# A change to a kernel

A Trainium2 kernel in raw Bass. Each change is traced through the code before it is run; then its result is given, and at the end why.

## The inputs

From the reference program:

~~~python
D_MODEL = 1024
BATCH = 1
SEQ = 1024
DEPTH = 1
DEC_BATCH = 8
DEC_SEQ = 4
PAST_LEN = 256
PAGE_SIZE = 128
N_HEADS_A = D_MODEL // 256
HEAD_DIM_A = 128
WIDTH_A = N_HEADS_A * HEAD_DIM_A
CONV_W = 4
DELTA_CHUNK = 64
WINDOWS = (128, 512, 2048)
DILATIONS = (1, 4, 16)
N_GROUPS = 3
HEADS_PER_GROUP = D_MODEL // 256
HEAD_DIM_B = 64
N_HEADS_B = N_GROUPS * HEADS_PER_GROUP
WIDTH_B = N_HEADS_B * HEAD_DIM_B
WIDTH_B_OUT = HEADS_PER_GROUP * HEAD_DIM_B
Q_BLOCK = 128
D_FF = 4 * D_MODEL
IN_SPLITS = (3 * WIDTH_A, WIDTH_A, N_HEADS_A, N_HEADS_A, WIDTH_B, WIDTH_B, WIDTH_B, D_MODEL, D_MODEL)
N_IN = 3 * WIDTH_A + WIDTH_A + 2 * N_HEADS_A + 3 * WIDTH_B + 2 * D_MODEL
EPS = 1e-6
kernel_name = 'dilated_delta_hybrid_step'
_drawn_inputs = setup_inputs
def setup_inputs(seed: int = 0) -> dict:
    key = jax.random.key(seed)
    ks = jax.random.split(key, 20)
    f32 = jnp.float32
    def nrm(k, shape, s=1.0):
        return jax.random.normal(k, shape, f32) * s
    wl = [min(w, PAST_LEN) for w in WINDOWS]
    dt = jnp.exp(jax.random.uniform(ks[11], (DEPTH, N_HEADS_A), f32,
                                    float(np.log(1e-3)), float(np.log(1e-1))))
    return {
        'x_prompt': nrm(ks[0], (BATCH, SEQ, D_MODEL)),
        'x_sample': nrm(ks[1], (DEC_BATCH, DEC_SEQ, D_MODEL)),
        'cache_win0': nrm(ks[2], (DEPTH, DEC_BATCH, wl[0], 2, HEADS_PER_GROUP, HEAD_DIM_B)),
        'cache_win1': nrm(ks[3], (DEPTH, DEC_BATCH, wl[1], 2, HEADS_PER_GROUP, HEAD_DIM_B)),
        'cache_win2': nrm(ks[4], (DEPTH, DEC_BATCH, wl[2], 2, HEADS_PER_GROUP, HEAD_DIM_B)),
        'state_delta': nrm(ks[5], (DEPTH, DEC_BATCH, N_HEADS_A, HEAD_DIM_A, HEAD_DIM_A), 0.3),
        'state_conv': nrm(ks[6], (DEPTH, DEC_BATCH, CONV_W - 1, 3 * WIDTH_A)),
        'norm1': 1.0 + nrm(ks[7], (DEPTH, D_MODEL), 0.02),
        'w_in': nrm(ks[8], (DEPTH, D_MODEL, N_IN), D_MODEL ** -0.5),
        'conv_w': nrm(ks[9], (DEPTH, CONV_W, 3 * WIDTH_A), CONV_W ** -0.5),
        'a_log': jnp.log(jax.random.uniform(ks[10], (DEPTH, N_HEADS_A), f32, 1.0, 16.0)),
        'dt_bias': dt + jnp.log(-jnp.expm1(-dt)),
        'gnorm_a': 1.0 + nrm(ks[12], (DEPTH, HEAD_DIM_A), 0.02),
        'w_br_a': nrm(ks[13], (DEPTH, WIDTH_A, D_MODEL), WIDTH_A ** -0.5),
        'w_br_b': nrm(ks[14], (DEPTH, WIDTH_B_OUT, D_MODEL), WIDTH_B_OUT ** -0.5),
        'w_out': nrm(ks[15], (DEPTH, D_MODEL, D_MODEL), D_MODEL ** -0.5),
        'norm2': 1.0 + nrm(ks[16], (DEPTH, D_MODEL), 0.02),
        'w_up': nrm(ks[17], (DEPTH, D_MODEL, D_FF), D_MODEL ** -0.5),
        'w_down': nrm(ks[18], (DEPTH, D_FF, D_MODEL), D_FF ** -0.5),
        'final_norm': 1.0 + nrm(ks[19], (D_MODEL,), 0.02),
    }
def setup_inputs(seed=0):
    import zlib
    import numpy as np
    out = dict(_drawn_inputs(seed))
    spreads = {}
    factors = {'gnorm_a': 8.0, 'norm2': 3.264, 'final_norm': 2.848}
    for name, (base, spread) in spreads.items():
        noise = np.random.default_rng([zlib.crc32(name.encode()), seed]).standard_normal(out[name].shape)
        drawn = base * np.exp(spread * noise) if base else spread * noise
        out[name] = jnp.asarray(drawn.astype(out[name].dtype))
    for name, factor in factors.items():
        out[name] = (out[name] * factor).astype(out[name].dtype)
    return out
~~~

## The kernel

This version passes the check below. Parts that the changes do not touch are left out, as marked.

~~~python
from contextlib import ExitStack
import numpy as np
import concourse.bass as bass
from concourse import mybir
F32, F32R = mybir.dt.float32, mybir.dt.float32r
ALU, ACT, AX = mybir.AluOpType, mybir.ActivationFunctionType, mybir.AxisListType
P = 128
D, DFF = 1024, 4096
TP, NSEQ, TSEQ = 1024, 8, 4
TS = NSEQ * TSEQ
T = TP + TS
NG, TN = 3, (TP + NSEQ * TSEQ) // 3
KD = D // P
NH, HD = 4, 128
WA = NH * HD
NCH = TP // P
NT9 = NCH + 1
PAST = 256
WIN, DIL = (128, 512, 2048), (1, 4, 16)
NHB, HB = 4, 64
# ... lines 21 to 25 left out
EPS = 1e-6
# ... lines 27 to 77 left out
class Chain:
    def __init__(self, sem, lengths, name):
        self.sem, self.lengths, self.name, self.base, self.n = sem, lengths, name, 0, 0
    def link(self, eng, ins):
        self.n += 1
        ins.then_inc(self.sem, 1)
        eng.wait_ge(self.sem, self.base + self.n)
    def rounds(self, eng, name, times, body):
        key = f"{self.name} {name}"
        base, n = self.base, self.n
        with eng.Fori(0, times) as i:
            self.base, self.n = base + n + i * self.lengths.get(key, 0), 0
            body(i)
            per = self.n
        self.lengths[key] = per
        self.base, self.n = base, n + times * per
# ... lines 94 to 102 left out
N_AB, N_HEAD, N_ATT, N_GA, N_BR, N_OUT, N_MLP = 0, 1, 33, 49, 51, 59, 67
def build(nc, a, lengths):
    ctx = ExitStack()
    with ctx:
        def sb(name, shape, dt=F32, scope=None):
            return (scope or ctx).enter_context(nc.sbuf_tensor(name, shape, dt))
        S = {}
        def sem(name):
            if name not in S:
                S[name] = ctx.enter_context(nc.semaphore(name))
            return S[name]
# ... lines 114 to 118 left out
        oa_d = dram("oa_scratch", [NH, P, T])
# ... lines 120 to 122 left out
        hH, hL = sb("hH", [P, KD, T], F32R), sb("hL", [P, KD, T], F32R)
        Wraw = sb("Wraw", [P, 2, KD, P])
        WH, WL = sb("WH", [P, 2, KD, P], F32R), sb("WL", [P, 2, KD, P], F32R)
        ident, ones = sb("ident_sb", [P, P]), sb("ones", [P, 1])
        vec, vec_rows = sb("vec", [P, 25]), sb("vec_rows", [25, P])
        fill = sb("fill", [P, 2, TN])
        ssx, rx = sb("ssx", [P, 16]), sb("rx", [P, 16])
        NORM1, NORM2, FNORM, GNORM = 0, 8, 16, 24
        dense = [ctx.enter_context(nc.psum_tensor(f"dense{t}", [P, 512], F32)) for t in range(NG)]
        work = [ctx.enter_context(nc.psum_tensor(f"work{t}", [P, 512], F32)) for t in range(5)]
        w_in = a["w_in"][0].rearrange("(k p) n -> p k n", p=P)
        tiles9 = [(TN * g + P * k, P if k < 2 else TN - 2 * P) for g in range(NG) for k in range(3)]
        chV, chA, chG = (Chain(sem(n), lengths, n) for n in ("own_vector", "own_scalar", "own_pool"))
        V, A, G, PE = nc.vector, nc.scalar, nc.gpsimd, nc.tensor
# ... lines 137 to 143 left out
        def split_hi(act, n0, n, loads, k=KD):
# ... lines 145 to 148 left out
        def split_lo(pool, n0, n, k=KD):
            s = n0 % 2
            pool.wait_ge(sem("w_hi"), n + 1)
            G.tensor_tensor(WL[:, s, 0:k], Wraw[:, s, 0:k], WH[:, s, 0:k].bitcast(F32),
                            ALU.subtract).then_inc(sem("w_split"), 1)
        def product(n0, t, out, xH, xL, k0=0, nk=KD):
# ... lines 155 to 161 left out
        def job(pe, n0, n, t, xH=None, xL=None):
            if t == 0:
                pe.wait_ge(sem("w_split"), n + 3)
            pe.wait_ge(sem(f"d_free{t}"), n)
            product(n0, t, dense[t], hH if xH is None else xH, hL if xL is None else xL).then_inc(sem("d_done"), 1)
# ... lines 167 to 191 left out
        def done(eng, n, t):
            eng.wait_ge(sem("d_done"), 3 * n + t + 4)
# ... lines 194 to 210 left out
            sp.dma_start(ident[:], a["ident"]).then_inc(sem("consts"), 16)
# ... lines 212 to 226 left out
        def start_scalar(act):
            def square(m):
                n = tiles9[m][1]
                act.wait_ge(sem(f"x_in{m % 2}"), 16 * (m // 2 + 1 + (m == 8)))
                A.activation(junk[0:n, :], xt[0:n, m % 2], ACT.Square, accum_out=ssx[0:n, m:m + 1]).then_inc(sem("squares"), 1)
                act.wait_ge(sem("squares"), m + 1)
# ... lines 233 to 236 left out
            for m in range(9):
                c, n = tiles9[m]
                act.wait_ge(sem("mean"), m + 1)
                A.activation(rx[0:n, m:m + 1], rx[0:n, m:m + 1], ACT.Sqrt).then_inc(sem("root"), 1)
                if m < 8:
                    square(m + 1)
                for half in range(2):
                    act.wait_ge(sem("turned"), 2 * m + half + 1)
                    for k in range(4):
                        kk = 4 * half + k
                        ins = A.activation(hH[:, kk, c:c + n], work[2 * (m % 2) + half][:, k * P:k * P + n], ACT.Copy,
                                           scale=vec[:, NORM1 + kk:NORM1 + kk + 1])
                    ins.then_inc(sem("h_hi"), 1)
                if m == 0:
                    split_hi(act, N_AB, N_AB, 1)
        def start_vector(dve):
            def mean(m):
                n = tiles9[m][1]
                dve.wait_ge(sem("squares"), m + 1)
                V.tensor_scalar(rx[0:n, m:m + 1], ssx[0:n, m:m + 1], 1.0 / D, EPS, ALU.mult, ALU.add).then_inc(sem("mean"), 1)
# ... lines 257 to 259 left out
                dve.wait_ge(sem("root"), m + 1)
                chV.link(dve, V.reciprocal(rx[0:n, m:m + 1], rx[0:n, m:m + 1]))
                if m >= 2:
                    dve.wait_ge(sem("turned"), 2 * (m - 1))
# ... lines 264 to 267 left out
                    dve.wait_ge(sem("h_hi"), 2 * m + half + 1)
# ... lines 269 to 273 left out
                    ins.then_inc(sem("h_lo"), 1)
# ... lines 275 to 283 left out
                        pe.wait_ge(sem("h_lo"), 2 * (m - 2) + half + 1)
# ... lines 285 to 288 left out
                    ins.then_inc(sem("turned"), 1)
# ... lines 290 to 302 left out
        turned = sb("turned", [P, NT9, 3, P], F32, sc_d)
# ... lines 304 to 340 left out
        tokens = [(P * t, P) for t in range(NCH)] + [(TP, TS)]
# ... lines 342 to 349 left out
            pool.wait_ge(sem("h_lo"), 18)
# ... lines 351 to 407 left out
                pe.wait_ge(sem("h_lo"), 6 * (t + 1))
                job(pe, N_AB, N_AB, t)
            pe.wait_ge(sem("rows_ready"), 1)
            pe.wait_ge(sem("h_lo"), 18)
# ... lines 412 to 516 left out
            act.wait_ge(sem("mean"), NT9 + 2 * h + 1)
            A.activation(ssn[:], ssn[:], ACT.Sqrt).then_inc(sem("root"), 1)
# ... lines 519 to 559 left out
            act.wait_ge(sem("mean"), NT9 + 2 * h + 2)
            A.activation(osum[:], osum[:], ACT.Sqrt).then_inc(sem("root"), 1)
# ... lines 562 to 592 left out
        def head_vector(dve, h):
# ... lines 594 to 625 left out
            V.tensor_scalar(ssn[:], work[4][:, 0:2 * NT9], EPS, None, ALU.add).then_inc(sem("mean"), 1)
# ... lines 627 to 632 left out
            dve.wait_ge(sem("root"), NT9 + 2 * h + 1)
# ... lines 634 to 664 left out
            dve.sem_inc(sem("at_made"), 1)
# ... lines 666 to 669 left out
            V.tensor_tensor(small8[:, 1], at[0:TS, NCH, 0:TS], work[3][0:TS, 0:TS], ALU.subtract).then_inc(sem("s8_read"), 1)
# ... lines 671 to 676 left out
            for i in range(1, BLK):
                prod = p_sys[:, 0:i * i].rearrange("s (c j) -> s c j", j=i)
# ... lines 679 to 681 left out
            dve.sem_inc(sem("t_solved"), 1)
# ... lines 683 to 685 left out
            for s in range(3):
                for half in range(2):
# ... lines 688 to 692 left out
                    V.tensor_tensor(tt_all[:, r], tt_all[:, r], work[3][:].rearrange("p (t i) -> p t i", i=P), ALU.subtract).then_inc(sem("tt_set"), 1)
# ... lines 694 to 704 left out
            dve.sem_inc(sem("s_final"), 1)
# ... lines 706 to 712 left out
            dve.sem_inc(sem("s0_new"), 1)
            dve.wait_ge(sem("o_read"), NT9 * h + NT9)
            V.tensor_scalar(osum[:], osum[:], 1.0 / HD, EPS, ALU.mult, ALU.add).then_inc(sem("mean"), 1)
            dve.wait_ge(sem("root"), NT9 + 2 * h + 2)
# ... lines 717 to 725 left out
            dve.sem_inc(sem("oa_ready"), 1)
        def head_tensor(pe, h):
# ... lines 728 to 753 left out
            for t, (c, n) in enumerate(tokens):
                if t >= 2:
                    pe.wait_ge(sem("ev_v"), NT9 * h + t - 1)
                PE.transpose(work[t % 2][0:n, 0:P], qkv[:, 1, c:c + n], ident[:, :]).then_inc(sem("fwd"), 1)
# ... lines 758 to 760 left out
                PE.transpose(work[2 + t % 2][0:n, P:2 * P], qkv[:, 2, c:c + n], ident[:, :]).then_inc(sem("fwd"), 1)
# ... lines 762 to 779 left out
            PE.transpose(work[2][0:TS, 0:TS], at[0:TS, NCH, 0:TS], ident[0:TS, 0:TS]).then_inc(sem("s8"), 1)
# ... lines 781 to 859 left out
        def back(pe, h, t):
# ... lines 861 to 863 left out
            if t == 0:
                pe.wait_ge(sem("mean"), NT9 + 2 * h + 1)
# ... lines 866 to 872 left out
        def head_stored(sp):
            sp.wait_ge(sem("oa_stored"), 16 * NH + 1)
            sp.wait_ge(sem("s0_stored"), 16 * NH + 1)
            sp.wait_ge(sem("state_stored"), 16 * NH + 1)
            sp.wait_ge(sem("tails_stored"), 96 * NH + 1)
            sp.wait_ge(sem("cache_out"), 48 * NH)
            for s in range(2):
                sp.wait_ge(sem(f"stored{s}"), 16 * 6 * NH + 1)
# ... lines 881 to 929 left out
        def att_sync(sp, g, i, first=False):
# ... lines 931 to 936 left out
            sp.dma_start(bias_p[:], a["bias_p"][g][bass.ds(i, 1)].rearrange("o p e k -> p (o e) k")).then_inc(sem("bias_in"), 16)
            sp.wait_ge(sem("min_s"), it + 1)
            sp.dma_start(bias_s[:], a["bias_s"][g][bass.ds(i, 1)].rearrange("o p k -> (o p) k")).then_inc(sem("bias_in"), 16)
# ... lines 940 to 951 left out
            sp.dma_start(raw[:], qkv_d[bass.ds(nxt, 1)].rearrange("o x p t -> p (o x) t")).then_inc(sem("raw_in"), 16)
        def att_pool(pool, g, i):
# ... lines 954 to 957 left out
            G.tensor_tensor(q_own[:], aq[:, 0:2, TP:T].rearrange("p (o e) t -> p o e t", o=1).to_broadcast([P, NSEQ + 1, 2, TS]), own_q[:], ALU.mult).then_inc(sem("q_own"), 1)
            for j in range(NFILL[g]):
                split_lo(pool, FILL0[g] + j, FILL0[g] + j + 2 + NFILL[g] * i)
        def att_scalar(act, g, i):
# ... lines 962 to 965 left out
            for dst, src, scale in ((2, 1, 1.0), (3, 2, 1.0), (0, 0, q_scale[:, 0:1]), (1, 0, q_scale[:, 1:2])):
                A.activation(aq[:, dst], raw[:, src], ACT.Copy, scale=scale).then_inc(sem("aq_set"), 1)
            act.wait_ge(sem("kv_stored"), before(KV_DMAS, g, i) + 1)
            act.wait_ge(sem("kvs_stored"), 256 * it + 1)
            for n in range(NCH):
                act.wait_ge(sem("kv_done"), NCH * it + n + 1)
                A.activation(kvt[:, n], work[4][:, 0:2 * P].rearrange("p (s d) -> p s d", s=2), ACT.Copy).then_inc(sem("kv_read"), 1)
                act.wait_ge(sem("mins"), NCH * it + n + 2)
                w = 2 * P if is_wide(g, n) else P
                for e in range(2):
                    ins = A.activation(prob[:, n % 2, e, 0:w], prob[:, n % 2, e, 0:w], ACT.Exp, scale=-1.0, bias=att[:, n, e, HB + 1:HB + 2],
                                       accum_out=att[:, n, e, HB:HB + 1])
# ... lines 978 to 991 left out
            A.activation(kvs[:], work[4][0:TS, 0:2 * P].rearrange("p (s d) -> p s d", s=2), ACT.Copy).then_inc(sem("kvs_read"), 1)
            for c in range(2 * (ncache(g) // P)):
                act.wait_ge(sem("kct_done"), (0, 4, 12)[g] + 2 * (ncache(g) // P) * i + c + 1)
                A.activation(kct_part(g, c), work[c % 2][:].rearrange("p (b k) -> p b k", k=ncache(g)), ACT.Copy).then_inc(sem("kct_read"), 1)
# ... lines 996 to 1014 left out
            A.activation(prob_s[:, 0:w], prob_s[:, 0:w], ACT.Exp, scale=-1.0, bias=att_s[:, HB + 1:HB + 2], accum_out=att_s[:, HB:HB + 1]).then_inc(sem("exp_s"), 1)
# ... lines 1016 to 1018 left out
            for e in range(2):
                act.dma_start(att_d[g, TP:T, bass.ds(2 * i + e, 1)].rearrange("t o x -> t (o x)"), att_s[TS * e:TS * e + TS]).then_inc(sem("att_s_stored"), 16)
# ... lines 1021 to 1023 left out
        def att_vector(dve, g, i):
# ... lines 1025 to 1028 left out
            for n in range(NCH + 1):
# ... lines 1030 to 1041 left out
                if n >= 1:
                    dve.wait_ge(sem("pv_done"), NCH * it + n)
                    V.tensor_copy(att[:, n - 1, :, 0:HB], work[3][:, 0:2 * HB].rearrange("p (e d) -> p e d", e=2)).then_inc(sem("o_read_t"), 1)
# ... lines 1045 to 1047 left out
            V.tensor_tensor_reduce(prob_s[:, 0:w], work[2][0:2 * TS, 0:w], bias_s[:, 0:w], 1.0, 3e38, ALU.add, ALU.min,
                                   att_s[:, HB + 1:HB + 2]).then_inc(sem("min_s"), 1)
# ... lines 1050 to 1059 left out
        def att_tensor(pe, g, i):
# ... lines 1061 to 1119 left out
            PE.matmul(work[2][0:2 * TS, w:w + TS], q_own[:, NSEQ], aq[:, 2, TP:T], start=True, stop=True).then_inc(sem("s_smp"), 1)
# ... lines 1121 to 1124 left out
            for n in range(nt):
                PE.transpose(work[3][:, 64 * n:64 * n + 64], prob_s[:, P * n:P * n + P], ident[0:2 * TS, 0:2 * TS])
            PE.transpose(work[3][0:TS, 128:192], prob_s[:, w:w + TS], ident[0:2 * TS, 0:2 * TS]).then_inc(sem("pt_s"), 1)
# ... lines 1128 to 1143 left out
            PE.transpose(work[2][0:2 * TS, 0:P], att_st[:], ident[:, :]).then_inc(sem("st_turned"), 1)
# ... lines 1145 to 1151 left out
        def between_scalar(act):
            act.wait_ge(sem("oa_ready"), NH)
# ... lines 1154 to 1159 left out
            sp.wait_ge(sem("kv_stored"), 16 * 2 * sum(KV_DMAS) + 1)
            sp.wait_ge(sem("kvs_stored"), 256 * 6 + 1)
            sp.wait_ge(sem("att_stored"), 16 * 2 * sum(ATT_DMAS) + 1)
            sp.wait_ge(sem("att_s_stored"), 32 * 6 + 1)
            sp.wait_ge(sem("raw_in"), 16 * 7)
        sc_e = ExitStack()
        ones_all = sb("ones_all", [P, P], F32, sc_e)
        x1 = sb("x1", [P, KD, T], F32, sc_e)
        sc_c = ExitStack()
        oaH, oaL = sb("oaH", [P, NH, T], F32R, sc_c), sb("oaL", [P, NH, T], F32R, sc_c)
# ... lines 1170 to 1196 stand in the diff
            for j in range(2):
# ... lines 1198 to 1207 stand in the diff
                    (raw[:, NH:NH + 2], a["w_br_b"][0].rearrange("(k p) n -> p k n", p=P)[:, :, bass.ds((2 * i + j) * P, P)])])
            def branch_gates(i, j):
                b = 2 * i + j
                sp.wait_ge(sem("summed"), 3 * b + 3)
                for x, src in enumerate((ga_d, gb_d)):
                    sp.dma_start(gates[:, j, x], src[bass.ds(b, 1)].rearrange("o p t -> (o p) t")).then_inc(sem(f"gates_in{j}"), 16)
            for j in range(2):
                branch_w(0, j)
            for j in range(2):
                sp.wait_ge(sem("ga_last"), 3 * j + 3)
                sp.dma_start(ga_d[6 + j], ga_last[:, j]).then_inc(sem("gate_stored"), 16)
# ... lines 1219 to 1225 stand in the diff
                    branch_w(i + 1, j)
            for j in range(2):
                branch_gates(KD // 2 - 1, j)
            w_out = a["w_out"][0].rearrange("(k p) n -> p k n", p=P)
            with sp.Fori(0, KD // 2) as i:
# ... lines 1231 to 1240 stand in the diff
                    load_cols(sp, N_MLP + m, N_MLP + m + 16 * q, w_up, q * D + m * P)
# ... lines 1242 to 1248 stand in the diff
                dst = a["y_prompt"][0, c:c + n] if t < NCH else a["y_sample"].rearrange("b t d -> (b t) d")
                sp.dma_start(dst, y[0:n, t % 2]).then_inc(sem(f"stored{t % 2}"), 16)
            sp.wait_ge(sem("stored0"), 16 * (48 + 5) + 1)
# ... lines 1252 to 1266 stand in the diff
                    for t in range(NG):
                        pool.wait_ge(sem("h_hi"), 3 * b + t + 19)
                        cols = slice(TN * t, TN * t + TN)
                        G.tensor_tensor(hL[:, bass.ds(b, 1), cols], summed[:, t:t + 1, 0], hH[:, bass.ds(b, 1), cols].bitcast(F32), ALU.subtract).then_inc(sem("h_lo"), 1)
                    split_lo(pool, n0, n0 + 2 + 2 * i)
            with pool.Fori(0, KD // 2) as i:
                for j in range(2):
# ... lines 1274 to 1304 stand in the diff
                    A.activation(ga_last[:, j, TN * t:TN * t + TN], dense[t][:, 0:TN], ACT.Sigmoid).then_inc(sem(f"d_free{t}"), 1)
                for t in range(NG):
# ... lines 1307 to 1314 stand in the diff
            def branch(i, last):
                for j in range(2):
                    b = 2 * i + j
                    for t in range(NG):
                        act.wait_ge(sem("summed"), 3 * b + t + 7)
                        A.activation(hH[:, bass.ds(b, 1), TN * t:TN * t + TN], summed[:, t:t + 1, 0], ACT.Copy).then_inc(sem("h_hi"), 1)
                    if last:
                        split_hi(act, N_OUT + j, N_OUT + j, 34 + j)
                    else:
                        split_hi(act, N_BR + j, N_BR + j + 2 + 2 * i, 29 + j + 2 * i, 6)
            with act.Fori(0, KD // 2 - 1) as i:
                branch(i, False)
            branch(KD // 2 - 1, True)
            with act.Fori(0, KD // 2) as i:
                for j in range(2):
                    n0, o = N_OUT + j, 2 * i + j
                    for t in range(NG):
                        done(act, n0 + 2 * i, t)
                        A.activation(x1[:, bass.ds(o, 1), TN * t:TN * t + TN], dense[t][:, 0:TN].rearrange("p (o t) -> p o t", o=1), ACT.Copy).then_inc(sem(f"d_free{t}"), 1)
                    split_hi(act, n0, n0 + 2 + 2 * i, (n0 + 2) // 2 + 5 + i)
# ... lines 1335 to 1348 stand in the diff
                    for t in range(NG + 1):
                        if t < NG:
                            done(act, n0 + m + 16 * q, t)
# ... lines 1352 to 1409 stand in the diff
                    V.tensor_tensor(obL[:, :, c:c + n], work[(t - 1) % 2][:, 0:2 * P].rearrange("p (k t) -> p k t", k=2)[:, :, 0:n],
                                    obH[:, :, c:c + n].bitcast(F32), ALU.subtract).then_inc(sem("ob_split"), 1)
            dve.wait_ge(sem("gate_stored"), 32 + 1)
            with dve.Fori(0, KD // 2) as i:
                for j in range(2):
                    n0, b = N_BR + j, 2 * i + j
                    dve.wait_ge(sem(f"gates_in{j}"), 32 * i + 32)
                    for t in range(NG):
                        cols = slice(TN * t, TN * t + TN)
                        done(dve, n0 + 2 * i, t)
                        if j:
                            dve.wait_ge(sem("h_lo"), 3 * b + t + 16)
                        V.tensor_tensor(summed[:, t, 0], dense[t][:, 0:TN], gates[:, j, 0, cols], ALU.mult)
                        V.tensor_tensor(summed[:, t, 1], work[t][:, 0:TN], gates[:, j, 1, cols], ALU.mult).then_inc(sem(f"d_free{t}"), 1)
                        dve.wait_ge(sem(f"d_free{t}"), n0 + 1 + 2 * i)
# ... lines 1425 to 1431 stand in the diff
                    n0, o = N_OUT + j, 2 * i + j
# ... lines 1433 to 1474 stand in the diff
        def end_tensor(pe):
            for j in range(2):
                for t in range(NG):
                    job(pe, N_GA + j, N_GA + j, t)
            for t, (c, n) in enumerate(tokens):
                pe.wait_ge(sem("ob_made"), t + 1)
# ... lines 1481 to 1490 stand in the diff
                    pe.wait_ge(sem("w_split"), n0 + 3 + 2 * i)
                    for t in range(NG):
                        pe.wait_ge(sem(f"d_free{t}"), n0 + 2 * i)
                        product(n0, t, dense[t], oaH, oaL, 0, NH)
                        product(n0, t, work[t], obH, obL, NH, 2).then_inc(sem("d_done"), 1)
            pe.wait_ge(sem("h_lo"), 42)
            with pe.Fori(0, KD // 2) as i:
                for j in range(2):
                    n0, o = N_OUT + j, 2 * i + j
                    for t in range(NG):
                        job(pe, n0, n0 + 2 * i, t)
# ... lines 1502 to 1532 stand in the diff
                    for k in range(4):
                        ins = PE.transpose(work[2 * (t % 2) + x][0:n, P * k:P * k + P], x1[:, 4 * x + k, c:c + n], ident[:, :])
                    ins.then_inc(sem("turned"), 1)
        block = ctx.enter_context(nc.Block())
        @block.sync
        def _(sp):
            start_sync(sp)
            ab_sync(sp)
            with sp.Fori(0, NH) as h:
                head_sync(sp, h)
            att_sync(sp, 0, 0, first=True)
            att_sync(sp, 0, 1)
            for g in range(1, 3):
                with sp.Fori(0, 2) as i:
# ... lines 1547 to 1549 left out
        def _(pool):
            start_pool(pool)
            ab_pool(pool)
            chG.rounds(pool, "heads", NH, lambda h: head_pool(pool, h))
            for g in range(3):
                chG.rounds(pool, f"attention {g}", 2, lambda i: att_pool(pool, g, i))
            end_pool(pool)
        @block.scalar
        def _(act):
            start_scalar(act)
            ab_scalar(act)
            chA.rounds(act, "heads", NH, lambda h: head_scalar(act, h))
            between_scalar(act)
            for g in range(3):
                chA.rounds(act, f"attention {g}", 2, lambda i: att_scalar(act, g, i))
            end_scalar(act)
        @block.vector
        def _(dve):
            start_vector(dve)
            ab_vector(dve)
            chV.rounds(dve, "heads", NH, lambda h: head_vector(dve, h))
            for g in range(3):
                chV.rounds(dve, f"attention {g}", 2, lambda i: att_vector(dve, g, i))
# ... lines 1573 to 1602 left out
~~~

## The check

Each version is built for the chip and then run in the instruction-level simulator with its race detector on. The run must end, and the outputs must be finite and agree with the reference within bounds. A version can fail by a data race, a semaphore race, a deadlock, NaN or inf, wrong values, a read of memory that it has not written, or a refusal by the build. The simulator fills memory that was never written with NaN and refuses most reads of bytes that still belong to an earlier tile. The race detector takes semaphore waits and drains, with what follows from them, as order. Queue order serves between TensorE's matmuls and transposes, except in the row-tile case below; on another engine it does not order a compute instruction's write after an earlier compute instruction's read, whatever the distance. It also counts as data races, when nothing orders them, two engines on one PSUM bank and 32-partition quadrant, reads included; two matmuls from different row tiles of one tiling mode into one bank and quadrant; and two Pool instructions in which different Q7 cores both read or both write the same 16 partitions, the cores being counted from each operand's start partition. A wait on an engine's compute instruction covers its earlier compute instructions. Most reads of SBUF or PSUM bytes last written under another tensor's name are refused, padding included.

## Change 1, to the kernel above

~~~diff
--- before.py
+++ after.py
@@ -1170,27 +1170,28 @@
         obH, obL = sb("obH", [P, 2, T], F32R, sc_c), sb("obL", [P, 2, T], F32R, sc_c)
         gates = sb("gates", [P, 2, 2, T], F32, sc_c)
         summed = sb("summed", [P, NG, 2, TN], F32, sc_c)
-        prod, ob_tok = sb("prod", [P, 3, NHB, HB], F32, sc_c), sb("ob_tok", [P, 2, NHB * HB], F32, sc_c)
-        low, share = sb("low", [P, NT9, NHB], F32, sc_c), sb("share", [P, NT9, 3, NHB], F32, sc_c)
-        part_den = sb("part_den", [P, NT9, 3, NHB], F32, sc_c)
+        prod = sb("prod", [P, 2, 3, NHB * HB], F32, sc_c)
         sc_c.close()
-        st = x1[:].rearrange("p k t -> p (k t)")[:, 0:NT9 * 3 * NHB * (HB + 2)].rearrange(
+        flat, n_st, n_gh = x1[:].rearrange("p k t -> p (k t)"), NT9 * 3 * NHB * (HB + 2), NT9 * 3 * NHB
+        share, part_den = (flat[:, n_st + n_gh * x:n_st + n_gh * (x + 1)].rearrange("p (t g h) -> p t g h", t=NT9, g=3) for x in range(2))
+        low = flat[:, n_st + 2 * n_gh:n_st + 2 * n_gh + NT9 * NHB].rearrange("p (t h) -> p t h", t=NT9)
+        st = flat[:, 0:n_st].rearrange(
             "p (t g h x) -> p t g h x", t=NT9, g=3, h=NHB)
         oa_in = gates[:].rearrange("p a b t -> p (a b) t")
         ga_last = summed[:].rearrange("p g a t -> p (g a t)").rearrange("p (s t) -> p s t", s=2)
-        sc_m = ExitStack()
-        xcol = sb("xcol", [P, 2, NT9, P], F32, sc_m)
-        sq_in, sq_sum = sb("sq_in", [P, T], F32, sc_m), sb("sq_sum", [P, T], F32, sc_m)
-        rms, h2 = sb("rms", [P, NG, TN], F32, sc_m), sb("h2", [P, 2, TN], F32, sc_m)
-        sc_m.close()
         sc_u = ExitStack()
-        uH, uL = sb("uH", [P, KD, T], F32R, sc_u), sb("uL", [P, KD, T], F32R, sc_u)
-        uf, relu = sb("uf", [P, NG, TN], F32, sc_u), sb("relu", [P, NG, TN], F32, sc_u)
+        gH, gL = sb("gH", [P, KD, T], F32R, sc_u), sb("gL", [P, KD, T], F32R, sc_u)
+        room = sb("room", [P, 3 * T + NT9 * P - T], F32, sc_u)
         sc_u.close()
+        uH, uL = hH, hL
+        xcol = room[:, 0:NT9 * P].rearrange("p (t d) -> p t d", d=P)
+        sq_in, sq_sum = room[:, NT9 * P:NT9 * P + T], room[:, NT9 * P + T:NT9 * P + 2 * T]
+        uf, relu = (room[:, T * x:T * x + T].rearrange("p (g t) -> p g t", g=NG) for x in range(2))
+        rms2 = sq_sum.rearrange("p (g t) -> p g t", g=NG)
+        sq2_in = relu.rearrange("p g t -> p (g t)")
         sc_y = ExitStack()
         y, fnorm = sb("y", [P, 2, D], F32, sc_y), sb("fnorm", [P, D], F32, sc_y)
-        junk_y = sb("junk_y", [P, D // 2], F32, sc_y)
-        ssy, ry = sb("ssy", [P, NT9, 2], F32, sc_y), sb("ry", [P, NT9], F32, sc_y)
+        ry = sb("ry", [P, NT9], F32, sc_y)
         sc_y.close()
         sc_e.close()
         def end_sync(sp):
@@ -1198,10 +1199,10 @@
                 load_cols(sp, N_GA + j, N_GA + j, w_in, C_GA + (6 + j) * P)
             att_end(sp)
             sp.wait_ge(sem("zeroed"), 8)
-            sp.dma_start(oa_in, oa_d.rearrange("k p t -> p k t")).then_inc(sem("oa_loaded"), 16)
             for g in range(3):
                 sp.dma_start(st[:, 0:NCH, g], att_d[g, 0:TP].rearrange("(t p) h x -> p t h x", p=P)).then_inc(sem("st_loaded"), 16)
             sp.dma_start(st[0:TS, NCH], att_d[:, TP:T].rearrange("g t h x -> t g h x")).then_inc(sem("st_loaded"), 16)
+            sp.dma_start(oa_in, oa_d.rearrange("k p t -> p k t")).then_inc(sem("oa_loaded"), 16)
             def branch_w(i, j):
                 load_w(sp, N_BR + j, N_BR + j + 2 * i, lambda raw: [
                     (raw[:, 0:NH], a["w_br_a"][0].rearrange("(k p) n -> p k n", p=P)[:, :, bass.ds((2 * i + j) * P, P)]),
@@ -1219,7 +1220,7 @@
             sp.wait_ge(sem("gate_stored"), 32 + 1)
             for s in range(2):
                 sp.wait_ge(sem(f"stored{s}"), 16 * 48 + 1)
-            sp.wait_ge(sem("oa_split"), 1)
+            sp.wait_ge(sem("oa_split"), 2)
             with sp.Fori(0, KD // 2 - 1) as i:
                 for j in range(2):
                     branch_gates(i, j)
@@ -1231,10 +1232,10 @@
                 for j in range(2):
                     n0, o = N_OUT + j, 2 * i + j
                     load_cols(sp, n0, n0 + 2 * i, w_out, o * P)
-                    sp.wait_ge(sem("summed"), 3 * KD + 6)
-                    sp.wait_ge(sem("x1_made"), 3 * o + 3)
-                    sp.dma_start(xcol[:, j, 0:NCH], a["x_prompt"][0].rearrange("(t p) d -> p t d", p=P)[:, :, bass.ds(o * P, P)]).then_inc(sem(f"gates_in{j}"), 16)
-                    sp.dma_start(xcol[0:TS, j, NCH], a["x_sample"].rearrange("b t d -> (b t) d")[:, bass.ds(o * P, P)]).then_inc(sem(f"gates_in{j}"), 16)
+                    sp.wait_ge(sem("h_lo"), 42)
+                    sp.wait_ge(sem("x_cols"), 3 * o + 1)
+                    sp.dma_start(xcol[:, 0:NCH], a["x_prompt"][0].rearrange("(t p) d -> p t d", p=P)[:, :, bass.ds(o * P, P)]).then_inc(sem(f"gates_in{j}"), 16)
+                    sp.dma_start(xcol[0:TS, NCH], a["x_sample"].rearrange("b t d -> (b t) d")[:, bass.ds(o * P, P)]).then_inc(sem(f"gates_in{j}"), 16)
             w_up, w_down = (a[n][0].rearrange("(k p) n -> p k n", p=P) for n in ("w_up", "w_down"))
             with sp.Fori(0, 4) as q:
                 for m in range(8):
@@ -1242,7 +1243,7 @@
                 for m in range(8):
                     load_w(sp, N_MLP + 8 + m, N_MLP + 8 + m + 16 * q, lambda raw: [
                         (raw, w_down[:, bass.ds(q * KD, KD), m * P:m * P + P])])
-            done(sp, N_MLP + 63, 2)
+            done(sp, N_MLP + 55, 2)
             sp.dma_start(fnorm[:], a["final_norm"].rearrange("(o d) -> o d", o=1).to_broadcast([P, D])).then_inc(sem("st_loaded"), 16)
             for t, (c, n) in enumerate(tokens):
                 sp.wait_ge(sem("y_made"), t + 1)
@@ -1252,15 +1253,17 @@
             sp.wait_ge(sem("stored1"), 16 * (48 + 4) + 1)
         def end_pool(pool):
             pool.sem_inc(sem("summed"), 6)
+            pool.sem_inc(sem("x_cols"), 1)
             pool.sem_inc(sem("x1_made"), 6)
             pool.sem_inc(sem("u_lo"), 3)
             att_end(pool)
             G.memset(ones_all[:], 1.0).then_inc(sem("zeroed"), 1)
             G.memset(st[:, NCH], 1.0).then_inc(sem("zeroed"), 1)
-            pool.wait_ge(sem("oa_hi"), 1)
-            G.tensor_tensor(oaL[:], oa_in, oaH[:].bitcast(F32), ALU.subtract).then_inc(sem("oa_split"), 1)
-            for j in range(2):
-                split_lo(pool, N_BR + j, N_BR + j, 6)
+            split_lo(pool, N_BR, N_BR, 6)
+            for x in range(2):
+                pool.wait_ge(sem("oa_hi"), x + 1)
+                G.tensor_tensor(oaL[:, 2 * x:2 * x + 2], oa_in[:, 2 * x:2 * x + 2], oaH[:, 2 * x:2 * x + 2].bitcast(F32), ALU.subtract).then_inc(sem("oa_split"), 1)
+            split_lo(pool, N_BR + 1, N_BR + 1, 6)
             with pool.Fori(0, KD // 2) as i:
                 for j in range(2):
                     n0, b = N_BR + j, 2 * i + j
@@ -1274,31 +1277,28 @@
                     n0, o = N_OUT + j, 2 * i + j
                     split_lo(pool, n0, n0 + 2 + 2 * i)
                     pool.wait_ge(sem("x1_squared"), o + 2)
-                    G.tensor_tensor(sq_sum[:], sq_sum[:], sq_in[:], ALU.add).then_inc(sem("sq_added"), 1)
+                    G.tensor_tensor(sq_sum, sq_sum, sq_in, ALU.add).then_inc(sem("sq_added"), 1)
                     pool.wait_ge(sem("sq_added"), o + 2)
-            for t in range(NG):
-                for m in range(KD):
-                    pool.wait_ge(sem("h_hi"), KD * t + m + 43)
-                    G.tensor_tensor(hL[:, m, TN * t:TN * t + TN], h2[:, m % 2], hH[:, m, TN * t:TN * t + TN].bitcast(F32), ALU.subtract).then_inc(sem("h_lo"), 1)
             def group(q, last):
                 n0 = N_MLP
                 for m in range(8):
                     for t in range(NG):
                         k = 24 * q + 3 * m + t
                         pool.wait_ge(sem("u_hi"), k + 1)
-                        pool.wait_ge(sem("u_made"), k + 1)
                         cols = slice(TN * t, TN * t + TN)
                         G.tensor_tensor(uL[:, m, cols], uf[:, t], uH[:, m, cols].bitcast(F32), ALU.subtract).then_inc(sem("u_lo"), 1)
                     split_lo(pool, n0 + m, n0 + m + 2 + 16 * q)
                 for m in range(8):
                     if not (last and m >= 6):
                         split_lo(pool, n0 + m, n0 + 10 + m + 16 * q)
+                    if last and m:
+                        pool.wait_ge(sem("x1_squared"), KD + m + 2)
+                        G.tensor_tensor(sq_sum, sq_sum, sq2_in, ALU.add).then_inc(sem("sq_added"), 1)
+                        pool.wait_ge(sem("sq_added"), KD + m + 1)
             with pool.Fori(0, 3) as q:
                 group(q, False)
             group(3, True)
         def end_scalar(act):
-            act.wait_ge(sem("oa_loaded"), 16)
-            A.activation(oaH[:], oa_in, ACT.Copy).then_inc(sem("oa_hi"), 1)
             for j in range(2):
                 for t in range(NG):
                     done(act, N_GA + j, t)
@@ -1307,8 +1307,12 @@
                     act.wait_ge(sem(f"d_free{t}"), N_GA + j + 1)
                     act.sem_inc(sem("ga_last"), 1)
                 split_hi(act, N_BR + j, N_BR + j, 27 + j, 6)
-            act.wait_ge(sem("share_arg"), 1)
-            A.activation(share[:], share[:], ACT.Exp).then_inc(sem("share_exp"), 1)
+                if j == 0:
+                    act.wait_ge(sem("share_arg"), 1)
+                    A.activation(share, share, ACT.Exp).then_inc(sem("share_exp"), 1)
+                    act.wait_ge(sem("oa_loaded"), 16)
+                    for x in range(2):
+                        A.activation(oaH[:, 2 * x:2 * x + 2], oa_in[:, 2 * x:2 * x + 2], ACT.Copy).then_inc(sem("oa_hi"), 1)
             for t, (c, n) in enumerate(tokens):
                 act.wait_ge(sem("ob_turned"), t + 1)
                 A.activation(obH[:, :, c:c + n], work[t % 2][:, 0:2 * P].rearrange("p (k t) -> p k t", k=2)[:, :, 0:n], ACT.Copy).then_inc(sem("ob_hi"), 1)
@@ -1335,14 +1339,9 @@
                     act.wait_ge(sem("x1_made"), 3 * o + 9)
                     act.wait_ge(sem("sq_added"), o + 1)
                     apart(act)
-                    A.activation(sq_in[:], x1[:, bass.ds(o, 1)].rearrange("p o t -> p (o t)"), ACT.Square).then_inc(sem("x1_squared"), 1)
-            for t in range(NG):
-                act.wait_ge(sem("mean"), NT9 + 2 * NH + t + 1)
-                A.activation(rms[:, t], rms[:, t], ACT.Sqrt).then_inc(sem("root"), 1)
-            for t in range(NG):
-                for m in range(KD):
-                    act.wait_ge(sem("h2_made"), KD * t + m + 1)
-                    A.activation(hH[:, m, TN * t:TN * t + TN], h2[:, m % 2], ACT.Copy).then_inc(sem("h_hi"), 1)
+                    x = x1[:, bass.ds(o, 1)]
+                    A.activation(gH[:, bass.ds(o, 1)], x, ACT.Copy, scale=vec[:, bass.ds(NORM2 + o, 1)]).then_inc(sem("h_hi"), 1)
+                    A.activation(sq_in, x.rearrange("p o t -> p (o t)"), ACT.Square).then_inc(sem("x1_squared"), 1)
             def group(q, last):
                 n0 = N_MLP
                 for m in range(8):
@@ -1352,58 +1351,49 @@
                             act.wait_ge(sem("u_lo"), 24 * q + 3 * m + t + 1)
                             A.activation(relu[:, t], dense[t][:, 0:TN], ACT.Relu).then_inc(sem(f"d_free{t}"), 1)
                         if t >= 1:
-                            act.wait_ge(sem(f"d_free{t - 1}"), n0 + m + 1 + 16 * q)
+                            act.wait_ge(sem("u_made"), 24 * q + 3 * m + t)
                             done(act, n0 - 1 + 16 * q, t - 1)
-                            A.activation(uH[:, m, TN * (t - 1):TN * t], relu[:, t - 1], ACT.Square).then_inc(sem("u_hi"), 1)
+                            A.activation(uH[:, m, TN * (t - 1):TN * t], uf[:, t - 1], ACT.Copy).then_inc(sem("u_hi"), 1)
                     split_hi(act, n0 + m, n0 + m + 2 + 16 * q, (n0 + m + 2) // 2 + 5 + 8 * q)
                 for m in range(8):
                     if not (last and m >= 6):
                         split_hi(act, n0 + m, n0 + 10 + m + 16 * q, (n0 + m + 10) // 2 + 5 + 8 * q)
+                    if last:
+                        for t in range(NG):
+                            act.wait_ge(sem(f"d_free{t}"), N_MLP + 57 + m)
+                        act.wait_ge(sem("sq_added"), KD + max(m, 1))
+                        A.activation(sq2_in if m else sq_sum, x1[:, m], ACT.Square).then_inc(sem("x1_squared"), 1)
             with act.Fori(0, 3) as q:
                 group(q, False)
             group(3, True)
-            def square(t):
-                c, n = tokens[t]
-                for x in range(2):
-                    act.wait_ge(sem("turned"), 2 * (NT9 + t) + x + 1)
-                    chA.link(act, A.activation(junk_y[0:n], work[2 * (t % 2) + x][0:n, :], ACT.Square, accum_out=ssy[0:n, t, x:x + 1]))
-                act.sem_inc(sem("squares"), 1)
-            done(act, N_MLP + 63, 2)
-            square(0)
-            for t, (c, n) in enumerate(tokens):
-                act.wait_ge(sem("mean"), NT9 + 2 * NH + NG + t + 1)
-                A.activation(ry[0:n, t:t + 1], ry[0:n, t:t + 1], ACT.Sqrt).then_inc(sem("root"), 1)
-                if t < NCH:
-                    square(t + 1)
+            act.wait_ge(sem("mean"), NT9 + 2 * NH + 1)
+            A.activation(ry[:, 0:NCH], ry[:, 0:NCH], ACT.Sqrt)
+            A.activation(ry[0:TS, NCH:], ry[0:TS, NCH:], ACT.Sqrt).then_inc(sem("root"), 1)
         def end_vector(dve):
             dve.wait_ge(sem("st_loaded"), 64)
-            chV.link(dve, V.tensor_tensor(low[:], st[:, :, 0, :, HB + 1], st[:, :, 1, :, HB + 1], ALU.min))
-            chV.link(dve, V.tensor_tensor(low[:], low[:], st[:, :, 2, :, HB + 1], ALU.min))
+            chV.link(dve, V.tensor_tensor(low, st[:, :, 0, :, HB + 1], st[:, :, 1, :, HB + 1], ALU.min))
+            chV.link(dve, V.tensor_tensor(low, low, st[:, :, 2, :, HB + 1], ALU.min))
             for g in range(3):
-                ins = V.tensor_tensor(share[:, :, g], low[:], st[:, :, g, :, HB + 1], ALU.subtract)
+                ins = V.tensor_tensor(share[:, :, g], low, st[:, :, g, :, HB + 1], ALU.subtract)
             ins.then_inc(sem("share_arg"), 1)
             dve.wait_ge(sem("share_exp"), 1)
             for g in range(3):
                 ins = V.tensor_tensor(part_den[:, :, g], share[:, :, g], st[:, :, g, :, HB], ALU.mult)
             chV.link(dve, ins)
-            chV.link(dve, V.tensor_tensor(low[:], part_den[:, :, 0], part_den[:, :, 1], ALU.add))
-            chV.link(dve, V.tensor_tensor(low[:], low[:], part_den[:, :, 2], ALU.add))
-            chV.link(dve, V.reciprocal(low[:], low[:]))
+            chV.link(dve, V.tensor_tensor(low, part_den[:, :, 0], part_den[:, :, 1], ALU.add))
+            chV.link(dve, V.tensor_tensor(low, low, part_den[:, :, 2], ALU.add))
+            chV.link(dve, V.reciprocal(low, low))
             for g in range(3):
-                ins = V.tensor_tensor(share[:, :, g], share[:, :, g], low[:], ALU.mult)
+                ins = V.tensor_tensor(share[:, :, g], share[:, :, g], low, ALU.mult)
             chV.link(dve, ins)
             for t in range(NT9 + 1):
                 if t < NT9:
                     c, n = tokens[t]
-                    for g in range(3):
-                        w = share[0:n, t, g].rearrange("p (h o) -> p h o", o=1).to_broadcast([n, NHB, HB])
-                        ins = V.tensor_tensor(prod[0:n, g], st[0:n, t, g, :, 0:HB], w, ALU.mult)
-                    chV.link(dve, ins)
-                    chV.link(dve, V.tensor_tensor(prod[0:n, 0], prod[0:n, 0], prod[0:n, 1], ALU.add))
                     if t >= 2:
                         dve.wait_ge(sem("ob_turned"), t - 1)
-                    V.tensor_tensor(ob_tok[0:n, t % 2].rearrange("p (h d) -> p h d", h=NHB), prod[0:n, 0], prod[0:n, 2], ALU.add).then_inc(sem("ob_made"), 1)
-                    dve.wait_ge(sem("ob_made"), t + 1)
+                    w = share[0:n, t].rearrange("p g (h o) -> p (g h) o", o=1).to_broadcast([n, 3 * NHB, HB])
+                    V.tensor_tensor(prod[0:n, t % 2].rearrange("p g (h d) -> p (g h) d", h=NHB),
+                                    st[0:n, t].rearrange("p g h x -> p (g h) x")[:, :, 0:HB], w, ALU.mult).then_inc(sem("ob_made"), 1)
                 if t >= 1:
                     c, n = tokens[t - 1]
                     dve.wait_ge(sem("ob_hi"), t)
@@ -1425,7 +1415,7 @@
                         V.tensor_tensor(summed[:, t, 0], summed[:, t, 0], summed[:, t, 1], ALU.add).then_inc(sem("summed"), 1)
                         dve.wait_ge(sem("summed"), 3 * b + t + 7)
                 dve.wait_ge(sem("h_lo"), 6 * i + 24)
-            V.memset(sq_sum[:], 0.0).then_inc(sem("x1_squared"), 1)
+            V.memset(sq_sum, 0.0).then_inc(sem("x1_squared"), 1)
             cuts = ((0, 384), (384, 384), (768, 288))
             with dve.Fori(0, KD // 2) as i:
                 for j in range(2):
@@ -1433,42 +1423,41 @@
                     for t in range(NG):
                         dve.wait_ge(sem(f"d_free{t}"), n0 + 1 + 2 * i)
                     for t, (c, n) in enumerate(cuts):
-                        dve.wait_ge(sem("x_cols"), 3 * o + t + 1)
+                        dve.wait_ge(sem("x_cols"), 3 * o + t + 2)
                         x = x1[:, bass.ds(o, 1), c:c + n]
                         V.tensor_tensor(x, x, work[t][:, 0:n].rearrange("p (o t) -> p o t", o=1), ALU.add).then_inc(sem("x1_made"), 1)
+                    dve.wait_ge(sem("h_hi"), o + 43)
+                    V.scalar_tensor_tensor(out=gL[:, bass.ds(o, 1)], in0=x1[:, bass.ds(o, 1)], scalar=vec[:, bass.ds(NORM2 + o, 1)],
+                                           in1=gH[:, bass.ds(o, 1)].bitcast(F32), op0=ALU.mult, op1=ALU.subtract).then_inc(sem("h_lo"), 1)
             for t in range(NG):
                 dve.wait_ge(sem("sq_total"), t + 1)
-                V.tensor_scalar(rms[:, t], work[t][:, 0:TN], 1.0 / D, EPS, ALU.mult, ALU.add).then_inc(sem("mean"), 1)
-            for t in range(NG):
-                dve.wait_ge(sem("root"), NT9 + 2 * NH + t + 1)
-                chV.link(dve, V.reciprocal(rms[:, t], rms[:, t]))
-                for m in range(KD):
-                    k = KD * t + m
-                    if k >= 2:
-                        dve.wait_ge(sem("h_lo"), k + 41)
-                    V.scalar_tensor_tensor(out=h2[:, m % 2], in0=x1[:, m, TN * t:TN * t + TN], scalar=vec[:, NORM2 + m:NORM2 + m + 1], in1=rms[:, t],
-                                           op0=ALU.mult, op1=ALU.mult).then_inc(sem("h2_made"), 1)
-            with dve.Fori(0, 4) as q:
+                chV.link(dve, V.tensor_scalar(rms2[:, t], work[t][:, 0:TN], 1.0 / D, EPS, ALU.mult, ALU.add))
+                chV.link(dve, V.reciprocal(rms2[:, t], rms2[:, t]))
+            def group(q):
                 for m in range(8):
                     for t in range(NG):
                         dve.wait_ge(sem(f"d_free{t}"), N_MLP + m + 1 + 16 * q)
-                        V.tensor_tensor(uf[:, t], relu[:, t], relu[:, t], ALU.mult).then_inc(sem("u_made"), 1)
+                        chV.link(dve, V.tensor_tensor(uf[:, t], relu[:, t], relu[:, t], ALU.mult))
+                        V.tensor_tensor(uf[:, t], uf[:, t], rms2[:, t], ALU.mult).then_inc(sem("u_made"), 1)
                 for m in range(8):
                     for t in range(NG):
                         x = x1[:, m, TN * t:TN * t + TN]
                         done(dve, N_MLP + 8 + m + 16 * q, t)
                         V.tensor_tensor(x, x, dense[t][:, 0:TN], ALU.add).then_inc(sem(f"d_free{t}"), 1)
+            chV.rounds(dve, "mlp", 4, group)
+            dve.wait_ge(sem("sq_total"), NG + 1)
+            V.tensor_scalar(ry[:, 0:NCH], work[4][:, 0:NCH], 1.0 / D, EPS, ALU.mult, ALU.add)
+            V.tensor_scalar(ry[0:TS, NCH:], work[4][0:TS, NCH:NT9], 1.0 / D, EPS, ALU.mult, ALU.add).then_inc(sem("mean"), 1)
+            dve.wait_ge(sem("root"), NT9 + 2 * NH + 1)
+            V.reciprocal(ry[:, 0:NCH], ry[:, 0:NCH])
+            chV.link(dve, V.reciprocal(ry[0:TS, NCH:], ry[0:TS, NCH:]))
             dve.wait_ge(sem("st_loaded"), 80)
             for t, (c, n) in enumerate(tokens):
-                dve.wait_ge(sem("squares"), NT9 + t + 1)
-                chV.link(dve, V.tensor_tensor(ry[0:n, t:t + 1], ssy[0:n, t, 0:1], ssy[0:n, t, 1:2], ALU.add))
-                V.tensor_scalar(ry[0:n, t:t + 1], ry[0:n, t:t + 1], 1.0 / D, EPS, ALU.mult, ALU.add).then_inc(sem("mean"), 1)
-                dve.wait_ge(sem("root"), NT9 + 2 * NH + NG + t + 1)
-                chV.link(dve, V.reciprocal(ry[0:n, t:t + 1], ry[0:n, t:t + 1]))
                 if t >= 2:
                     dve.wait_ge(sem(f"stored{t % 2}"), 16 * (48 + t // 2) + 1)
                 for x in range(2):
                     half = slice(512 * x, 512 * x + 512)
+                    dve.wait_ge(sem("turned"), 2 * (NT9 + t) + x + 1)
                     ins = V.scalar_tensor_tensor(out=y[0:n, t % 2, half], in0=work[2 * (t % 2) + x][0:n, :], scalar=ry[0:n, t:t + 1], in1=fnorm[0:n, half],
                                                  op0=ALU.mult, op1=ALU.mult)
                 ins.then_inc(sem("y_made"), 1)
@@ -1481,10 +1470,11 @@
                 if t >= 2:
                     pe.wait_ge(sem("ob_split"), t - 1)
                 for k in range(2):
-                    ins = PE.transpose(work[t % 2][:, P * k:P * k + n], ob_tok[0:n, t % 2, P * k:P * k + P], ident[0:n, 0:n])
+                    for g in range(3):
+                        ins = PE.matmul(work[t % 2][:, P * k:P * k + n], prod[0:n, t % 2, g, P * k:P * k + P], ident[0:n, 0:n], start=(g == 0), stop=(g == 2))
                 ins.then_inc(sem("ob_turned"), 1)
             pe.wait_ge(sem("ob_split"), NT9)
-            pe.wait_ge(sem("oa_split"), 1)
+            pe.wait_ge(sem("oa_split"), 2)
             with pe.Fori(0, KD // 2) as i:
                 for j in range(2):
                     n0 = N_BR + j
@@ -1502,31 +1492,37 @@
                     pe.wait_ge(sem(f"gates_in{j}"), 32 * i + 160)
                     pe.wait_ge(sem("x1_made"), 3 * o + 6)
                     for t, (c, n) in enumerate(tokens):
-                        ins = PE.transpose(work[t // 3][:, P * (t % 3):P * (t % 3) + n], xcol[0:n, j, t], ident[0:n, 0:n])
+                        ins = PE.transpose(work[t // 3][:, P * (t % 3):P * (t % 3) + n], xcol[0:n, t], ident[0:n, 0:n])
                         if t % 3 == 2:
                             ins.then_inc(sem("x_cols"), 1)
-            pe.wait_ge(sem("sq_added"), KD + 1)
-            pe.wait_ge(sem("x1_made"), 3 * KD + 6)
+            pe.wait_ge(sem("h_lo"), 42 + KD)
             for t in range(NG):
-                PE.matmul(work[t][:, 0:TN], ones_all[:, :], sq_sum[:, TN * t:TN * t + TN], start=True, stop=True).then_inc(sem("sq_total"), 1)
-            for t in range(NG):
-                pe.wait_ge(sem("h_lo"), KD * t + KD + 42)
-                job(pe, N_MLP, N_MLP, t)
+                job(pe, N_MLP, N_MLP, t, gH, gL)
+                if t == 0:
+                    pe.wait_ge(sem("sq_added"), KD + 1)
+                    pe.wait_ge(sem("x1_made"), 3 * KD + 6)
+                    for x in range(NG):
+                        PE.matmul(work[x][:, 0:TN], ones_all[:, :], sq_sum[:, TN * x:TN * x + TN], start=True, stop=True).then_inc(sem("sq_total"), 1)
             def group(q, first):
                 for m in range(first, 8):
                     for t in range(NG):
-                        job(pe, N_MLP + m, N_MLP + m + 16 * q, t)
+                        job(pe, N_MLP + m, N_MLP + m + 16 * q, t, gH, gL)
                 for m in range(8):
                     for t in range(NG):
                         if m == 0:
                             pe.wait_ge(sem("u_lo"), 24 * q + 25 + t)
-                        job(pe, N_MLP + 8 + m, N_MLP + 8 + m + 16 * q, t, uH, uL)
+                        job(pe, N_MLP + 8 + m, N_MLP + 8 + m + 16 * q, t)
             group(0, 1)
             with pe.Fori(0, 3) as q:
                 group(q + 1, 0)
             for t in range(NG):
                 pe.wait_ge(sem(f"d_free{t}"), N_MLP + 64)
             for t, (c, n) in enumerate(tokens):
+                if t == 2:
+                    pe.wait_ge(sem("sq_added"), 2 * KD)
+                    for x, (cx, nx) in enumerate(tokens):
+                        ins = PE.matmul(work[4][0:nx, x:x + 1], sq_sum[:, cx:cx + nx], ones[:, 0:1], start=True, stop=True)
+                    ins.then_inc(sem("sq_total"), 1)
                 if t >= 2:
                     pe.wait_ge(sem("y_made"), t - 1)
                 for x in range(2):
~~~

### Trace

1. Hunks in order.
 - Allocation: `prod` becomes [P,2,3,256]; `low`, `share`, `part_den` become views of `x1`. `gH`, `gL`, `room` replace `xcol`, `sq_in`, `sq_sum`, `rms`, `h2`, `uf`, `relu`, and `uH, uL = hH, hL`. `junk_y` and `ssy` go.
 - Sync: the `oa_in` load moves last; `oa_split` waits become 2; `xcol` is single; `done(sp, N_MLP + 55, 2)`.
 - Pool: `x_cols` preset 1; split in halves; h2 loop removed; late square additions.
 - Scalar: exp and oaH reordered; gH written; `uH` from `uf`; late squares; one root.
 - Vector: one multiply per token; gL; `rms2`; `ry` for all tokens.
 - Tensor: three matmuls sum groups; gH/gL jobs; column sums in `work[4]`.

2. Space. Row bytes: T=1056, KD*T*4=33792. sc_c holds oaH, oaL 2x16896, obH, obL 2x8448, gates 16896, summed 3*2*352*4=8448, prod 2*3*256*4=6144: total 82176. The old sum had prod 3072, ob_tok 2048, low 144, share and part_den 432 each: 82160. Growth is 16 bytes. sc_u holds gH, gL 67584 and room (3168+1152-1056=3264)*4=13056: 80640, below sc_c. `ones_all` and `x1` stay outside. The old sc_u was uH, uL 67584 + 8448 = 76032. The maximum is sc_c, up 16 bytes before any padding. Whether the old kernel sat within 16 bytes of the limit cannot be formed from the print.

3. x1 views. n_st=9*3*4*66=7128, n_gh=108, so the end is 7128+216+36=7380 < 8448. `share` [P,9,3,4]. Does anything write unwritten parts? `share[:, :, g]` covers all partitions, t=8 included; `st[:, NCH]` is memset to 1.0 first, then rows 0:32 loaded. Same coverage as before. `x1` is later overwritten by end_scalar after the branches, which wait on `d_done` of N_OUT; that follows `h_lo` 42 and the whole ob chain. Vector's reads of st precede `ob_made`, PE waits them. Closed.

4. `oa_in` sits in gates; sync loads it after `att_end`, whose waits are unchanged. `share_exp`: Scalar at j=0 waits `share_arg`, which needs `st_loaded` 64. Sync issues those loads before branch_w. Does sync's branch_w stall on them? No, they come earlier. split_hi(N_BR) waits w loads of branch_w(0,0), issued after; branch_w waits for the raw slot from GA splits, done in att rounds. Pool's split_lo(N_BR) needs `w_hi` from split_hi(N_BR), Scalar order GA0, split_hi(N_BR), exp, oaH halves, GA1, split_hi(N_BR+1). Pool: split_lo(N_BR), oaL halves, split_lo(N_BR+1). This agrees. PE does GA jobs 0 and 1 first; GA1 needs w_split N_GA+1, given earlier. No cycle.

5. `prod` two slots. Vector at t=2 waits `ob_turned` 1 before slot 0: transposes of t=0 complete. `ob_made` is t+1, waited by PE. Operand: share[0:n,t] [n,3,4] to (g h), broadcast 64; st strides g 264, h 66 merge; prod (g h) merges 256/64. Same-engine reader of `share`: linked. PE: K=n, M=128, N=n; each k group starts afresh, g=0 clears the bank's bits, then g=1,2 add. k=1's clearing comes after k=0 ended, data kept. Operands are fp32 both; ident fp32. Sum on PE of fp32 products with identity: fp32 matmul is precise. For t=8, n=32, partitions 0:32 of prod slot 0 were written. Closed.

6. gH, gL in sc_u overlay sc_c: offset 0..33792 is oaH and oaL exactly; gL covers obH, obL, and gates (50688..67584); room 67584..80640 covers summed (to 76032) and prod (to 82176). gH write at o=0 by Scalar: after `x1_made` 9, which follows x_cols transposes, which follow PE's `pe.wait_ge(sem("h_lo"), 42)` and jobs; oaH/oaL reads by PE products precede on PE. `done(act...)` covers. gL write by Vector waits `h_hi` 43+: Scalar's copy; PE reads of ob covered by x_cols. Gates were read by Vector itself: Vector writes after its own read; `summed` read by Vector: waited `summed`; the gates reads carry d_free, waited. oa_in reads by Pool and Scalar: oa_split 2 waited by PE, covered through x_cols. The oaL write by Pool, likewise.

7. `room` at `V.memset(sq_sum, 0.0)`: sq_sum is room floats 1152..2208, bytes 72192..76416, over `summed` tail and prod start. Summed readers: Scalar h_hi copies and Pool h_lo; Vector waits `h_lo` 6i+24 at i=3: 42. Pool waited h_hi. Prod readers: PE, covered through ob_turned; Vector's own prod writes covered by PE completion. xcol DMA: sync waits `h_lo` 42 and `x_cols` 3o+1. o=0: 1 is preset; o=1: 4 = all three of o=0 done. But three tiles per increment; x_cols third covers all. Do Pool's presets of `x_cols` race? Vector waits 3o+t+2: o=0,t=0 is 2, preset plus first. The increment order between Pool's preset and PE's: is a wait for 1 meetable by PE's increment? PE's first comes after xcol's gates_in, which follows sync's wait on 1, so only the preset can meet it. Closed. Room's xcol 67584..72192 over summed: Vector's summed read of all is ordered by Scalar's waits on summed. Yes.

8. xcol single: rows 0:TS of tile 8 only read. gates_in wait `32*i+160`: gates_in{j} had 4*32=128 before, so 160 at i=0, unchanged. Sync order: load_cols then xcol; PE's job for o+1 does not need xcol; no cycle: sync at o=1 waits x_cols 4, PE needs xcol 0 loaded, x1_made 6 preset. PE for o=1 waits x1_made 9. Closed. Next, load_cols(o+1) slots: raw loads delayed only.

9. sq: Scalar `sq_in` write waits `sq_added` o+1 and Pool adds, wait x1_squared o+2. sq_added preset 1 is unseen; unchanged. `h_hi` before: counts 42 after branches (18+24). Vector waits o+43: matches. But the bare gH copy is fp32 x1 into F32R, scale vec column by dynamic index; vec is [P,25], NORM2=8. A per-partition scalar AP at a dynamic offset: earlier ones were static. The register offset is encoded as for operands; the skill pages show no prohibition. In shape, x [P,1,T], scale [P,1].

10. `h_lo` 42+8=50 before PE jobs. Vector increments once per o. In Vector, gL reads x1 just written by Vector in three cuts: does a wait order that? h_hi o+43 follows Scalar's wait x1_made 3o+9, which is all three (preset 6). Covered. Vector's next x1 write is another column; fine. Magnitude: no rms before up; u=relu(g W)^2 * rms^2, with rms2 = reciprocal(mean+eps). Since relu(rx)^2 = r^2 relu(x)^2, correct. Norm2 factor 3.264 is in vec.

11. MLP buffers. uf is room 0..1056, relu 1056..2112, rms2 = sq_sum 1152+1056? sq_in = room[1152:2208], sq_sum = room[2208:3264]. This corrects step 7: sq_sum is bytes 76416..80640, over prod only (76032..82176); the conclusion holds through PE. relu 1056..2112 overlaps xcol tail and sq_in, not sq_sum. Relu's first write by Scalar after done(N_MLP): PE waited h_lo 50 and x_cols; sq_in read by Pool: Scalar's relu at m=0,t=0 comes after PE job t=0, which waits h_lo 50 only, not sq_added 9. relu t=0 is floats 1056..1408, overlapping sq_in from 1152, read by Pool's last add. Order? Scalar waits `u_lo` 24q+3m+t+1 = 1 before relu t=0, and u_lo has preset 3, from Pool early. `done(act, N_MLP, 0)` needs PE job 0: waits `w_split` N_MLP+3. Pool's split_lo for N_MLP is issued within the out loop at o=6 (n0+2+2i = N_OUT+2+6 = N_OUT+8 = N_MLP), before the add of o=6; and N_MLP+1 at o=7, before the last add (o=7). So w_split N_MLP+3 does not cover the last add (the threshold 3 offset corresponds to weight N_MLP or presets 2). Other waits on Scalar after its last Square: split_hi before? The loop's `split_hi(n0+2+2i)` precedes. In the group the Scalar reaches `done` with t=0. Old sequence: `mean` wait.

12. Is there another path? PE: job t=0, then d_done inc, then waits sq_added 9. Relu t=0 needs only done(...,0). Vector's h_lo 50 depends on h_hi 50 (the gH copy), which precedes Square on Scalar. Pool's last add waits x1_squared 9, given by Square at o=7. So Scalar: Square(o=7), then relu t=0 after done, with Pool still reading sq_in. The lines `act.wait_ge(sem("sq_added"), o + 1)` at o=7 reach 8, i.e. the add of o=6. The group's lines show `if t < NG: done(...)` then `u_lo` wait, then relu. PE's d_free0 for N_MLP: waits Vector/Scalar only. So nothing printed orders Pool's read of sq_in[0:256] (o=7) against Scalar's write of relu[:,0].

13. Timing: the job takes 8 k-tiles times several products of 352, about 24 matmuls, so the add probably ends first in time; the detector still does not count time as order. Does any d_done wait bring order? PE job 0's waits: `w_split` N_MLP+3. With N_AB's split_lo n=0 giving the count, the offset is checked: `pool.wait_ge(sem("w_hi"), n + 1)`, and job waits n+3 on w_split. Two increments per weight? split_lo gives one; Scalar's split_hi at 145–148 may give w_hi only. If w_split is preset 2, N_MLP+3 means splits 0..N_MLP. The preset fits `load_w` waiting for Raw slot reuse. So the last covered Pool instruction is split N_MLP at o=6.

14. Remaining places, briefly. `rms2` overwrites sq_sum: Vector waits `sq_total` t+1 while PE's later total still reads slice t+1 only; slice t is complete. Late `sq_sum` write by Scalar at m=0 waits d_free N_MLP+57, after the last u. sq2_in is relu: last relu read is by Vector, covered. `work[4]` sums from banks distinct from work[0..3]. `ry` rows fine. uH=hH writes: previous hH readers are N_OUT jobs, complete before N_MLP done. Sums K=128, M=nx, N=1, fine.

15. Weighing: an open access is the relu[:,0] write against Pool's last `sq_in` read. Its left-out lines are the helpers, and the printed waits leave it unordered. Forecast: a data race.

Verdict before the run: it fails with a data race (chance of passing: 30 in 100).

### Result

The version failed with a data race.

~~~text
RaceCondition: Single-core race (core 0)
WRITE(room) without proper synchronization with prior op READ(room) which is Pool instruction #170, but this WRITE is only synchronized with Pool instructions through #168.
Prior Instruction I-1135 :  PL TensorTensor wait:S[x1_squared]>=R[Pool_tmp_1132] out=[dt.float32@room_set+2208:[[3264, 128], [1, 1056]]] in=[dt.float32@room_set+2208:[[3264, 128], [1, 1056]], dt.float32@room_set+1152:[[3264, 128], [1, 1056]]] op=AluOpType.add  update:S[sq_added]++1
Current Instruction I-3632 : ACT Activation wait:S[u_lo]>=R[Activation_tmp_3629] out=[dt.float32@room_set+1056:[[3264, 128], [1, 352]]] in=[dt.float32@dense0_set:[[512, 128], [1, 352]], 0, 1, 0] func=ActivationFunctionType.Relu  update:S[d_free0]++1
~~~

## Trying a fix

Steps 11 and 12 found it: Pool #170 is the last `sq_in` read, `room` floats 1152 to 2207, and the Relu writes 1056 to 1407, synchronized only through #168. Scalar needs `sq_added` at `KD + 1` before its first group; that also covers `relu[:, 1]` and `relu[:, 2]`.

~~~diff
--- before.py
+++ after.py
@@ -1364,4 +1364,5 @@
                         act.wait_ge(sem("sq_added"), KD + max(m, 1))
                         A.activation(sq2_in if m else sq_sum, x1[:, m], ACT.Square).then_inc(sem("x1_squared"), 1)
+            act.wait_ge(sem("sq_added"), KD + 1)
             with act.Fori(0, 3) as q:
                 group(q, False)
~~~

The count 9 includes the add of `o = 7`, so every Relu follows Pool's last `sq_in` read. That add needs only the Square and weight halves which Scalar issues before the new wait, so no cycle appears. Later `sq_added` increments come from Pool after the counted ones. Space is unchanged. The risk left is a second fault in the reused `room`, the late squares or the numerics, which the first one hid. Chance of passing: 79 in 100.

The patched version passed the check.

The run confirms the added wait and shows no second fault; it was not run on a chip. The patch cures the race, giving up only the overlap of the first Relu with Pool's last add. Only `relu[:, 0]` needed the wait: for `relu[:, 1]` and `relu[:, 2]`, PE waits for `sq_added` 9 before their jobs, and Scalar waits for those jobs. "needs only the Square and weight halves" is false: `x1_squared` 9 also counts Vector's `memset`.

## Why change 1 failed

The rule is the check's: off TensorE, only waits, drains and what follows from them give order. The Trainium skill says engines run in parallel and unsynchronised access is a real hazard. Before the change, Scalar's `mean` wait followed `sq_total`, and so the last add. A late add would read Relu output; nothing orders PE's first job and the add against each other, and whether the add ever ends late was not tested.

The trace in hindsight. The forecast was right. Steps 11 and 12 decided it, with the right pair and overlap. Step 7, "sq_sum is room floats 1152..2208, bytes 72192..76416", is false: `sq_sum` is 2208 to 3264, bytes 76416 to 80640, as step 11 corrects. Step 13, "the last covered Pool instruction is split N_MLP at o=6", is false: Scalar's wait for `sq_added` 8 covers the add of o=6, as step 12 had it. Step 13's `w_split` preset of 2 and its timing, "the add probably ends first", rested on left-out helper and product lines. Step 11's "PE waited h_lo 50 and x_cols" is false in its second half: PE increments `x_cols` and waits on it nowhere in the printed code, though its transposes out of `xcol` do come before job 0 in its queue. The first result settles the doubt about a hidden wait: there is none.

To carry over. When a change turns separate tensors into overlapping views and drops a stage with its waits, check that the first writer of each new view is ordered after the last reader on another engine, by its own wait or through others, including the reader of the final loop trip, whose increment the in-loop waits may not reach.
